# Marker increments after waits in the merge and expert phases, with a reordered step in the DVE routing chain

A Trainium2 kernel in raw Bass, reviewed for correctness before it was run.

## The reference

~~~python
import functools
import jax, jax.numpy as jnp
from jax import lax
import numpy as np
D_MODEL = 1024
BATCH = 1
SEQ = 1024
DEPTH = 1
DEC_BATCH = 1
DEC_SEQ = 64
PAST_LEN = 512
CHUNK = 64
Q_BLOCK = 128
H_FOX = 8
HD_FOX = 64
D_FOX = H_FOX * HD_FOX
D_CONV = 512
CONV_WIDTH = 31
CONV_STATE = CONV_WIDTH - 1
H_MEM = 4
HD_MEM = 128
D_MEM = H_MEM * HD_MEM
N_MEM = 256
N_BRANCH = 3
PEER_HEADS = 8
PEER_NKEYS = 128
PEER_N = PEER_NKEYS * PEER_NKEYS
PEER_DK = 256
PEER_TOPK = 16
PEER_TOK_BLOCK = 128
EPS = 1e-6
OFF_Q = 0
OFF_K = OFF_Q + D_FOX
OFF_V = OFF_K + D_FOX
OFF_F = OFF_V + D_FOX
OFF_GLU = OFF_F + H_FOX
OFF_MQ = OFF_GLU + 2 * D_CONV
OFF_G = OFF_MQ + D_MEM
IN_COLS = OFF_G + N_BRANCH * D_MODEL
kernel_name = 'fox_conformer_memory_peer_stream_step'
def rmsnorm(x, w):
    xf = x.astype(jnp.float32)
    xf = xf * lax.rsqrt(jnp.mean(xf * xf, axis=-1, keepdims=True) + EPS)
    return (xf * w.astype(jnp.float32)).astype(x.dtype)
def layernorm(x, w, b):
    xf = x.astype(jnp.float32)
    mu = jnp.mean(xf, axis=-1, keepdims=True)
    xc = xf - mu
    var = jnp.mean(xc * xc, axis=-1, keepdims=True)
    out = xc * lax.rsqrt(var + EPS) * w.astype(jnp.float32) + b.astype(jnp.float32)
    return out.astype(x.dtype)
def project_in(x, norm_w, w_in, b_f):
    N, T = x.shape[:2]
    z = rmsnorm(x, norm_w) @ w_in
    q = z[..., OFF_Q:OFF_K].reshape(N, T, H_FOX, HD_FOX)
    k = z[..., OFF_K:OFF_V].reshape(N, T, H_FOX, HD_FOX)
    v = z[..., OFF_V:OFF_F].reshape(N, T, H_FOX, HD_FOX)
    logf = jax.nn.log_sigmoid((z[..., OFF_F:OFF_GLU] + b_f).astype(jnp.float32))
    glu = z[..., OFF_GLU:OFF_MQ]
    a = glu[..., :D_CONV] * jax.nn.sigmoid(glu[..., D_CONV:])
    mq = z[..., OFF_MQ:OFF_G].reshape(N, T, H_MEM, HD_MEM)
    gates = jax.nn.sigmoid(z[..., OFF_G:].reshape(N, T, N_BRANCH, D_MODEL))
    return q, k, v, logf, a, mq, gates
def fox_block(qb, k, v, q_term, k_term, q_pos, k_pos):
    s = jnp.einsum('nqhd,nkhd->nhqk', qb, k).astype(jnp.float32) * (HD_FOX ** -0.5)
    bias = jnp.swapaxes(q_term, 1, 2)[..., :, None] + jnp.swapaxes(k_term, 1, 2)[..., None, :]
    mask = k_pos[None, :] <= q_pos[:, None]
    s = jnp.where(mask, s + bias, -jnp.inf)
    p = jax.nn.softmax(s, axis=-1).astype(v.dtype)
    return jnp.einsum('nhqk,nkhd->nqhd', p, v)
def fox_prompt(q, k, v, logf):
    N, T = q.shape[:2]
    c = jnp.cumsum(logf, axis=1)
    nb = T // Q_BLOCK
    pos = jnp.arange(T)
    qb = jnp.swapaxes(q.reshape(N, nb, Q_BLOCK, H_FOX, HD_FOX), 0, 1)
    cb = jnp.swapaxes(c.reshape(N, nb, Q_BLOCK, H_FOX), 0, 1)
    pb = pos.reshape(nb, Q_BLOCK)
    out = lax.map(lambda blk: fox_block(blk[0], k, v, blk[1], -c, blk[2], pos), (qb, cb, pb))
    return jnp.swapaxes(out, 0, 1).reshape(N, T, H_FOX, HD_FOX)
def fox_sample(q, k, v, logf, ck, cv, clogf):
    P = ck.shape[1]
    S = q.shape[1]
    clogf = clogf.astype(jnp.float32)
    cnew = jnp.cumsum(logf, axis=1)
    suffix = lax.cumsum(clogf, axis=1, reverse=True) - clogf
    k_term = jnp.concatenate([suffix, -cnew], axis=1)
    keys = jnp.concatenate([ck.astype(k.dtype), k], axis=1)
    vals = jnp.concatenate([cv.astype(v.dtype), v], axis=1)
    return fox_block(q, keys, vals, cnew, k_term, P + jnp.arange(S), jnp.arange(P + S))
def conv_branch(a, hist, w_dw, b_dw, ln_w, ln_b, w_o):
    full = jnp.concatenate([hist.astype(a.dtype), a], axis=1)
    y = lax.conv_general_dilated(full, w_dw[:, None, :], window_strides=(1,), padding='VALID',
                                 dimension_numbers=('NWC', 'WIO', 'NWC'),
                                 feature_group_count=D_CONV) + b_dw
    y = jax.nn.silu(layernorm(y, ln_w, ln_b))
    return y @ w_o, full[:, -CONV_STATE:]
def mem_kv(mem, norm_w, w_kv, k_norm_w):
    N, M = mem.shape[:2]
    m = rmsnorm(mem, norm_w) @ w_kv
    mk = rmsnorm(m[..., :D_MEM].reshape(N, M, H_MEM, HD_MEM), k_norm_w)
    mv = m[..., D_MEM:].reshape(N, M, H_MEM, HD_MEM)
    return mk, mv
def mem_branch(mq, mk, mv, w_o):
    N, T = mq.shape[:2]
    s = jnp.einsum('nqhd,nkhd->nhqk', mq, mk.astype(mq.dtype)).astype(jnp.float32) * (HD_MEM ** -0.5)
    p = jax.nn.softmax(s, axis=-1).astype(mq.dtype)
    o = jnp.einsum('nhqk,nkhd->nqhd', p, mv.astype(mq.dtype))
    return o.reshape(N, T, D_MEM) @ w_o
def peer(h, w_q, keys1, keys2, u, v):
    N, T, D = h.shape
    n = N * T
    nb = -(-n // PEER_TOK_BLOCK)
    flat = jnp.pad(h.reshape(n, D), ((0, nb * PEER_TOK_BLOCK - n), (0, 0)))
    def block(xb):
        B = xb.shape[0]
        q = (xb @ w_q).reshape(B, PEER_HEADS, 2, PEER_DK // 2)
        s1 = jnp.einsum('bhd,hkd->bhk', q[:, :, 0], keys1).astype(jnp.float32)
        s2 = jnp.einsum('bhd,hkd->bhk', q[:, :, 1], keys2).astype(jnp.float32)
        v1, i1 = lax.top_k(s1, PEER_TOPK)
        v2, i2 = lax.top_k(s2, PEER_TOPK)
        cand = (v1[..., :, None] + v2[..., None, :]).reshape(B, PEER_HEADS, PEER_TOPK * PEER_TOPK)
        cidx = (i1[..., :, None] * PEER_NKEYS + i2[..., None, :]).reshape(B, PEER_HEADS, PEER_TOPK * PEER_TOPK)
        top, pos = lax.top_k(cand, PEER_TOPK)
        idx = jnp.take_along_axis(cidx, pos, axis=-1)
        g = jax.nn.softmax(top, axis=-1).astype(xb.dtype)
        ue = u[idx]
        ve = v[idx]
        act = jax.nn.gelu(jnp.einsum('bd,bhkd->bhk', xb, ue), approximate=False)
        return jnp.einsum('bhk,bhkd->bd', g * act, ve)
    out = lax.map(block, flat.reshape(nb, PEER_TOK_BLOCK, D))
    return out.reshape(nb * PEER_TOK_BLOCK, D)[:n].reshape(N, T, D)
def layer(x, conv_hist, mk, mv, fox_fn, w):
    N, T = x.shape[:2]
    q, k, v, logf, a, mq, gates = project_in(x, w['norm1'], w['w_in'], w['b_f'])
    q = rmsnorm(q, w['fox_qn'])
    k = rmsnorm(k, w['fox_kn'])
    o_fox = fox_fn(q, k, v, logf).reshape(N, T, D_FOX) @ w['w_fox_o']
    o_conv, conv_state = conv_branch(a, conv_hist, w['w_dw'], w['b_dw'], w['ln_w'], w['ln_b'], w['w_conv_o'])
    o_mem = mem_branch(rmsnorm(mq, w['mem_qn']), mk, mv, w['w_mem_o'])
    merged = gates[:, :, 0] * o_fox + gates[:, :, 1] * o_conv + gates[:, :, 2] * o_mem
    x = x + merged @ w['w_out']
    x = x + peer(rmsnorm(x, w['norm2']), w['pq'], w['pk1'], w['pk2'], w['pu'], w['pv'])
    return x, k, v, logf, conv_state
def setup_inputs(seed: int = 0) -> dict:
    key = jax.random.key(seed)
    ks = iter(jax.random.split(key, 40))
    def nrm(shape, scale):
        return jax.random.normal(next(ks), shape, jnp.float32) * scale
    def gain(shape):
        return 1.0 + nrm(shape, 0.05)
    L = DEPTH
    return {
        'x_prompt': nrm((BATCH, SEQ, D_MODEL), 1.0),
        'x_sample': nrm((DEC_BATCH, DEC_SEQ, D_MODEL), 1.0),
        'mem_prompt': nrm((BATCH, N_MEM, D_MODEL), 1.0),
        'cache_fox_k': nrm((L, DEC_BATCH, PAST_LEN, H_FOX, HD_FOX), 1.0),
        'cache_fox_v': nrm((L, DEC_BATCH, PAST_LEN, H_FOX, HD_FOX), 1.0),
        'cache_fox_logf': jax.nn.log_sigmoid(2.5 + nrm((L, DEC_BATCH, PAST_LEN, H_FOX), 0.5)),
        'cache_conv': nrm((L, DEC_BATCH, CONV_STATE, D_CONV), 0.5),
        'cache_mem_k': nrm((L, DEC_BATCH, N_MEM, H_MEM, HD_MEM), 1.0),
        'cache_mem_v': nrm((L, DEC_BATCH, N_MEM, H_MEM, HD_MEM), 1.0),
        'norm1_w': gain((L, D_MODEL)),
        'w_in': nrm((L, D_MODEL, IN_COLS), D_MODEL ** -0.5),
        'b_forget': 2.5 + nrm((L, H_FOX), 0.5),
        'fox_q_norm': gain((L, HD_FOX)),
        'fox_k_norm': gain((L, HD_FOX)),
        'w_fox_o': nrm((L, D_FOX, D_MODEL), D_FOX ** -0.5),
        'w_dw': nrm((L, CONV_WIDTH, D_CONV), CONV_WIDTH ** -0.5),
        'b_dw': nrm((L, D_CONV), 0.02),
        'conv_ln_w': gain((L, D_CONV)),
        'conv_ln_b': nrm((L, D_CONV), 0.02),
        'w_conv_o': nrm((L, D_CONV, D_MODEL), D_CONV ** -0.5),
        'mem_norm_w': gain((L, D_MODEL)),
        'w_mem_kv': nrm((L, D_MODEL, 2 * D_MEM), D_MODEL ** -0.5),
        'mem_q_norm': gain((L, HD_MEM)),
        'mem_k_norm': gain((L, HD_MEM)),
        'w_mem_o': nrm((L, D_MEM, D_MODEL), D_MEM ** -0.5),
        'w_out': nrm((L, D_MODEL, D_MODEL), D_MODEL ** -0.5),
        'norm2_w': gain((L, D_MODEL)),
        'peer_w_q': nrm((L, D_MODEL, PEER_HEADS * PEER_DK), D_MODEL ** -0.5),
        'peer_keys1': nrm((L, PEER_HEADS, PEER_NKEYS, PEER_DK // 2), (PEER_DK // 2) ** -0.5),
        'peer_keys2': nrm((L, PEER_HEADS, PEER_NKEYS, PEER_DK // 2), (PEER_DK // 2) ** -0.5),
        'peer_u': nrm((L, PEER_N, D_MODEL), D_MODEL ** -0.5),
        'peer_v': nrm((L, PEER_N, D_MODEL), 0.3),
    }
def reference(x_prompt, x_sample, mem_prompt, cache_fox_k, cache_fox_v, cache_fox_logf, cache_conv,
              cache_mem_k, cache_mem_v, norm1_w, w_in, b_forget, fox_q_norm, fox_k_norm, w_fox_o,
              w_dw, b_dw, conv_ln_w, conv_ln_b, w_conv_o, mem_norm_w, w_mem_kv, mem_q_norm, mem_k_norm,
              w_mem_o, w_out, norm2_w, peer_w_q, peer_keys1, peer_keys2, peer_u, peer_v):
    xp = x_prompt
    xs = x_sample
    pk, pv, pf, pc, pmk, pmv = [], [], [], [], [], []
    sk, sv, sf, sc = [], [], [], []
    for l in range(DEPTH):
        w = dict(norm1=norm1_w[l], w_in=w_in[l], b_f=b_forget[l], fox_qn=fox_q_norm[l], fox_kn=fox_k_norm[l],
                 w_fox_o=w_fox_o[l], w_dw=w_dw[l], b_dw=b_dw[l], ln_w=conv_ln_w[l], ln_b=conv_ln_b[l],
                 w_conv_o=w_conv_o[l], mem_qn=mem_q_norm[l], w_mem_o=w_mem_o[l], w_out=w_out[l],
                 norm2=norm2_w[l], pq=peer_w_q[l], pk1=peer_keys1[l], pk2=peer_keys2[l],
                 pu=peer_u[l], pv=peer_v[l])
        mk_p, mv_p = mem_kv(mem_prompt, mem_norm_w[l], w_mem_kv[l], mem_k_norm[l])
        hist0 = jnp.zeros((xp.shape[0], CONV_STATE, D_CONV), xp.dtype)
        xp, k_p, v_p, f_p, c_p = layer(xp, hist0, mk_p, mv_p, fox_prompt, w)
        pk.append(k_p); pv.append(v_p); pf.append(f_p); pc.append(c_p); pmk.append(mk_p); pmv.append(mv_p)
        fox_s = functools.partial(fox_sample, ck=cache_fox_k[l], cv=cache_fox_v[l], clogf=cache_fox_logf[l])
        xs, k_s, v_s, f_s, c_s = layer(xs, cache_conv[l], cache_mem_k[l], cache_mem_v[l], fox_s, w)
        sk.append(k_s); sv.append(v_s); sf.append(f_s); sc.append(c_s)
    return (xp, xs,
            jnp.stack(pk), jnp.stack(pv), jnp.stack(pf), jnp.stack(pc), jnp.stack(pmk), jnp.stack(pmv),
            jnp.stack(sk), jnp.stack(sv), jnp.stack(sf), jnp.stack(sc))
_drawn_inputs = setup_inputs
def setup_inputs(seed=0):
    import zlib
    import numpy as np
    out = dict(_drawn_inputs(seed))
    spreads = {}
    factors = {'cache_fox_logf': 21.532,
     'fox_q_norm': 4.113,
     'b_dw': 2.803,
     'conv_ln_b': 4.258,
     'mem_q_norm': 7.335}
    for name, (base, spread) in spreads.items():
        noise = np.random.default_rng([zlib.crc32(name.encode()), seed]).standard_normal(out[name].shape)
        drawn = base * np.exp(spread * noise) if base else spread * noise
        out[name] = __import__('jax').numpy.asarray(drawn.astype(out[name].dtype))
    for name, factor in factors.items():
        out[name] = (out[name] * factor).astype(out[name].dtype)
    return out
~~~

## The kernel before

This version passed the check below.

Parts that the change does not touch are left out, as marked.

~~~python
from contextlib import ExitStack
import concourse.bass as bass
from concourse import mybir
F32 = mybir.dt.float32
U32 = mybir.dt.uint32
ALU = mybir.AluOpType
ACT = mybir.ActivationFunctionType
AX = mybir.AxisListType.X
P = 128
D = 1024
KC = D // P
SEQ = 1024
NT = SEQ // P
SAM = 64
SAMPLE = NT
PAST = 512
TOK = SEQ + P
HF, DF = 8, 64
HM, DM = 4, 128
NMEM = 256
DC = 512
CT = DC // P
CW = 31
HIST = CW - 1
NH, NK, TOPK = 8, 128, 16
NSLOT = NH * TOPK
EPS = 1e-6
MASKED = -1e30
LOWEST = -3.4e38
C_GLU = 3 * HF * DF + HF
C_MQ = C_GLU + 2 * DC
C_G = C_MQ + HM * DM
GATES = 3 * D
BANK = 512
CONV_OUT = SEQ + HIST + SAM
# ... lines 36 to 58 left out
class Chain:
    def __init__(self, eng, sem):
        self.eng, self.sem, self.n = eng, sem, 0
        self.taken = 0
    def step(self, ins):
        ins.then_inc(self.sem, 1)
        self.n = self.n + 1
# ... lines 66 to 69 left out
    def link(self, ins):
        self.step(ins)
        self.wait()
class Phase:
# ... lines 74 to 81 left out
    def sb(self, name, shape, dt=F32):
        return self.stack.enter_context(self.nc.sbuf_tensor(f"{self.tag}_{name}", shape, dt))
    def banks(self, name, n):
        return self.stack.enter_context(self.nc.psum_tensor(f"{self.tag}_{name}_ps", [P, n, BANK], F32))
    def sem(self, name):
        return self.nc.alloc_semaphore(name=f"{self.tag}_{name}")
# ... lines 88 to 138 left out
def project(nc, c, tag, x_tile, vec0, weights, chunks, tiles, xT_out=None, forget=None, a_cols=None):
    with Phase(nc, tag) as p:
# ... lines 141 to 167 left out
        s_free = [p.sem(f"bank{k}_read") for k in range(3)]
        s_open = p.sem("turn_opened")
        s_sq, s_ss, s_rs, s_rsi, s_z1 = (p.sem(f"head_{n}") for n in ("squares", "sums", "roots", "scales", "scaled"))
        s_rows = {ch.name: p.sem(f"{ch.name}_rows_ready") for ch in chunks}
# ... lines 172 to 186 left out
        with nc.Block() as block:
# ... lines 188 to 276 left out
            def _(pe):
# ... lines 278 to 283 left out
                def emit(T):
# ... lines 285 to 296 left out
                    for ch in turns:
                        pe.wait_ge(s_rows[ch.name], T.n + 1)
                        prev, back = before(ch)
                        pe.wait_ge(s_keep[prev.name], T.n + 1 - back)
                        pe.sem_inc(s_open, 1)
                        for h in range(BANK // ch.turn):
                            ins = pe.transpose(bank_of(ch)[:, h, :], rows[ch.name][:, h * ch.turn:(h + 1) * ch.turn], c.ident[:])
# ... lines 304 to 307 left out
            def _(dve):
# ... lines 309 to 314 left out
                def emit(T):
                    n = T.n
                    if not T.last:
                        N = T.next()
# ... lines 319 to 323 left out
                    for k, ch in enumerate(chunks):
                        if ch.kind == "norm":
                            m = norms.index(ch)
                            H = BANK // ch.head
# ... lines 328 to 341 left out
                            dve.wait_ge(s_z1, n_norms * n + m + 1)
                            dve.sem_inc(s_free[ch.bank], 1)
                            dve.tensor_tensor(heads(rows[ch.name][:]), heads(rows[ch.name][:]),
                                              gains[ch.name][:].unsqueeze(1).broadcast_to([P, H, ch.head]),
                                              ALU.mult).then_inc(s_rows[ch.name], 1)
                        elif ch.kind == "copy":
# ... lines 348 to 350 left out
                            dve.wait_ge(s_rows[ch.name], n + 1)
                            dve.sem_inc(s_free[ch.bank], 1)
                        elif ch.kind == "glu_gate":
                            a = next(o for o in chunks if o.name == "ga")
# ... lines 355 to 358 left out
                            dve.wait_ge(s_rows["ga"], n + 1)
                            dve.sem_inc(s_free[a.bank], 1)
                            dve.sem_inc(s_free[ch.bank], 1)
                        elif ch.kind == "forget":
                            dve.wait_ge(s_chunk[T.b], n_chunks * T.u + k + 1)
                            dve.tensor_copy(forget[:, T.n, :], pC[:, ch.bank, 0:ch.width]).then_inc(s_rows[ch.name], 1)
                            dve.wait_ge(s_rows[ch.name], n + 1)
                            dve.sem_inc(s_free[ch.bank], 1)
                dve.wait_ge(s_gain, 16 * n_norms)
                norm_x(Tile(0, 0))
                tiles(dve, emit)
def decay(nc, io, scr, c):
    NC = PAST // P
    with Phase(nc, "decay") as p:
# ... lines 373 to 394 left out
        with nc.Block() as block:
# ... lines 396 to 461 left out
            def _(dve):
                s = Chain(dve, v)
                s.step(dve.memset(zeros[:], 0.0))
                s.step(dve.memset(ones_row[:], 1.0))
                dve.wait_ge(loaded, 64)
                s.link(dve.tensor_tensor(t[:], c.forget[:], bias[:].unsqueeze(1).broadcast_to([P, NT + 1, HF]), ALU.add))
# ... lines 468 to 484 left out
def gates_and_conv(nc, io, scr, c):
    NG = GATES // BANK
    with Phase(nc, "gates") as p:
# ... lines 488 to 497 left out
        with nc.Block() as block:
# ... lines 499 to 536 left out
            def _(act):
                act.sem_inc(s_sig, NG)
                def emit(T):
                    for j in range(NG):
# ... lines 541 to 564 left out
def attention(nc, c, tag, heads, K, dh, q_cols, k_cols, v_tiles, units, loads, out):
    scale = float(dh) ** -0.5
    U = len(units)
    n_groups = sum(len(u.groups) for u in units)
    assert U * 2 % 2 == 0 and 2 * n_groups % 2 == 0
    with Phase(nc, tag) as p:
# ... lines 571 to 577 left out
        S = [p.banks(f"scores{b}", 2) for b in range(2)]
        T = p.banks("turned", 2)
        O = p.banks("out", 2)
# ... lines 581 to 583 left out
        s_pv, s_inv, s_o, s_out = p.sems("pv", 2), p.sems("scale", 2), p.sems("o", 2), p.sems("o_stored", 2)
        s_open = p.sem("sample_opened")
        n_loads = len(loads(0, 0))
        class At:
# ... lines 588 to 600 left out
        with nc.Block() as block:
# ... lines 602 to 610 left out
            def _(pe):
# ... lines 612 to 625 left out
                def rest(i, a):
                    u = a.unit
                    pe.wait_ge(s_exp[a.slot], a.before + 1)
                    for (g, used), tiles in zip(a.group, u.groups):
                        pe.wait_ge(s_kept[g], used)
                        if u.rows < P:
                            pe.sem_inc(s_open, 1)
                        for k, (vt, keys) in enumerate(tiles):
                            at = (vt - u.values[0][0]) * P
# ... lines 635 to 638 left out
                    for (g, used), tiles in zip(a.group, u.groups):
                        pe.wait_ge(s_kept[g], used + 1)
                        if u.rows < P:
                            pe.sem_inc(s_open, 1)
                        for vt, keys in tiles:
                            k = vt - u.values[0][0]
# ... lines 645 to 647 left out
                    if a.m == U - 1:
                        pe.wait_ge(s_pv[a.slot], a.before + 1)
                        pe.sem_inc(s_head[a.b], 1)
                turns(pe, scores, rest)
            def keep(eng, copy, a, g_slot):
# ... lines 653 to 725 left out
def memory_attention(nc, io, scr, c):
    M = NMEM // P
    units = [Unit(t * P, P, 0, NMEM, [(j, P) for j in range(M)], False, t) for t in range(NT)]
    units.append(Unit(SEQ, SAM, NMEM, NMEM, [(M + j, P) for j in range(M)], False, SAMPLE))
    v_p = io["mem_v_prompt"][0, 0].rearrange("(t p) h d -> h p t d", p=P)
    v_c = io["cache_mem_v"][0, 0].rearrange("(t p) h d -> h p t d", p=P)
    every = slice(None)
    attention(nc, c, "mem", HM, DM, DM, SEQ + SAM, 2 * NMEM, 2 * M, units, lambda h, b: [
        (("qT",), scr["mqT"][h, :, 0:SEQ + SAM]), (("kT", every, slice(0, NMEM)), scr["mkT"][0, h]),
        (("kT", every, slice(NMEM, 2 * NMEM)), scr["mkT"][1, h]),
        (("v", every, slice(0, M)), v_p[h]), (("v", every, slice(M, 2 * M)), v_c[h])], scr["mem"])
def merge(nc, io, scr, c):
    BK = DC // P
    with Phase(nc, "merge") as p:
        w = {n: p.sb(n, [P, BK, D]) for n in ("w_fox_o", "w_mem_o", "w_conv_o")}
        w_out = p.sb("w_out", [P, KC, D])
        gain = p.sb("norm2_gain", [P, D])
        zeros = p.sb("zeros", [P - SAM, D])
        fox, mem, y, gates, x = ([p.sb(f"{n}{b}", shape) for b in range(2)] for n, shape in (
            ("fox", [P, DC]), ("mem", [P, DC]), ("y", [P, CT, P]), ("gates", [P, GATES]), ("x", [P, D])))
        stats, mv, std, rstd = p.sb("ln_stats", [P, 6]), p.sb("ln_mean_var", [P, 2]), p.sb("ln_std", [P, 1]), p.sb("ln_scale", [P, 1])
        yn = p.sb("y_normed", [P, DC])
        turned = {n: p.sb(f"{n}_T", [P, BK, P]) for n in ("fox", "mem", "conv")}
        m, part = p.sb("merged", [P, D]), p.sb("gated_part", [P, D])
        mT = p.sb("merged_T", [P, KC, P])
        x2, h2, junk = p.sb("x2", [P, D]), p.sb("h2", [P, D]), p.sb("junk", [P, D])
        ss, root, inv = p.sb("x2_sum", [P, 1]), p.sb("x2_root", [P, 1]), p.sb("x2_scale", [P, 1])
        pY, pF, pM, pN = (p.banks(n, 1) for n in ("y_rows", "fox_T", "mem_T", "yn_T"))
        pP, pX = p.banks("products", 2), p.banks("merged_T", 2)
        s_w, s_gain, s_zero, s_zout = (p.sem(n) for n in ("w_in_sbuf", "gain_in_sbuf", "zeroed", "zeros_stored"))
        s_in, s_x2 = p.sems("tile_in_sbuf", 2), p.sems("x2_done", 2)
        s_y, s_f, s_m, s_ynT, s_mT = (p.sem(n) for n in ("y_turned", "fox_turned", "mem_turned", "yn_turned", "merged_turned"))
        s_fk, s_mk, s_silu, s_mk2 = (p.sem(n) for n in ("foxT_kept", "memT_kept", "silu", "mergedT_kept"))
        s_ln, s_std, s_yn = p.sem("ln_step"), p.sem("ln_root"), p.sem("y_normed")
        s_prod, s_used = p.sem("product"), p.sems("product_read", 2)
        s_gate, s_sq, s_root, s_h, s_h2 = (p.sem(n) for n in ("gate_step", "x2_squares", "x2_root", "h2_step", "h2"))
        s_rstd, s_x2a = p.sem("ln_scale"), p.sem("x2_first_half")
        s_x2out, s_h2out = p.sem("x2_stored"), p.sem("h2_stored")
        x_p = io["x_prompt"][0].rearrange("(t p) d -> t p d", p=P)
        y_view = scr["y"].rearrange("j p t -> p j t")
        with nc.Block() as block:
            @block.sync
            def _(sp):
                for n in ("w_fox_o", "w_mem_o", "w_conv_o"):
                    sp.dma_start(w[n][:], io[n][0].rearrange("(k p) n -> p k n", p=P)).then_inc(s_w, 16)
                sp.dma_start(w_out[:], io["w_out"][0].rearrange("(k p) n -> p k n", p=P)).then_inc(s_w, 16)
                sp.dma_start(gain[:], io["norm2_w"][0].partition_broadcast(P)).then_inc(s_gain, 16)
                sp.wait_ge(s_zero, 1)
                for n in ("x2", "h2"):
                    sp.dma_start(scr[n][SAMPLE, SAM:P, :], zeros[:]).then_inc(s_zout, 16)
                def stores(T):
                    n = SAM if T.sample else P
                    sp.wait_ge(s_x2[T.b], T.u + 1)
                    sp.dma_start(scr["x2"][T.n, 0:n, :], x2[0:n, :]).then_inc(s_x2out, 16)
                    sp.wait_ge(s_h2, T.n + 1)
                    sp.dma_start(scr["h2"][T.n, 0:n, :], h2[0:n, :]).then_inc(s_h2out, 16)
                all_tiles(sp, stores)
                sp.wait_ge(s_x2out, 16 * (NT + 1))
                sp.wait_ge(s_h2out, 16 * (NT + 1))
                sp.wait_ge(s_zout, 32)
            @block.gpsimd
            def _(pool):
                def load(T):
                    n = SAM if T.sample else P
                    b = T.b
                    pool.wait_ge(s_x2[b], T.u)
                    pool.dma_start(fox[b][0:n, :], scr["fox"][T.n, 0:n, :]).then_inc(s_in[b], 16)
                    pool.dma_start(mem[b][0:n, :], scr["mem"][T.n, 0:n, :]).then_inc(s_in[b], 16)
                    pool.dma_start(y[b][:, :, 0:n], y_view[:, :, SEQ + HIST:] if T.sample else y_view[:, :, bass.ts(T.n, P)])\
                        .then_inc(s_in[b], 16)
# ... lines 796 to 854 left out
                    act.wait_ge(s_ln, 2 * N + 2)
                    act.wait_ge(s_yn, N)
                    act.activation(std[0:n, :], mv[0:n, 1:2], ACT.Sqrt, bias=c.eps[0:n, 0:1]).then_inc(s_std, 1)
                def emit(T):
                    n, N = (SAM if T.sample else P), T.n
                    act.wait_ge(s_ynT, N + 1)
                    act.wait_ge(s_prod, 8 * N)
                    for k in range(BK):
                        ins = act.activation(turned["conv"][:, k, 0:n], pN[:, 0, k * P:k * P + n], ACT.Silu,
                                             scale=c.vec[:, V_LNW + k:V_LNW + k + 1], bias=c.vec[:, V_LNB + k:V_LNB + k + 1])
                    ins.then_inc(s_silu, 1)
                    if not T.last:
                        act.wait_ge(s_prod, 8 * N + 4)
                        keep_branches(T.next())
                    act.wait_ge(s_mT, N + 1)
                    act.wait_ge(s_prod, 8 * N)
                    act.activation(mT[:, :, 0:n], pX[:].rearrange("p a (k t) -> p (a k) t", t=P)[:, :, 0:n], ACT.Copy).then_inc(s_mk2, 1)
                    act.wait_ge(s_x2[T.b], T.u + 1)
                    act.wait_ge(s_h2, N)
                    act.wait_ge(s_sq, N)
                    act.activation(junk[0:n, :], x2[0:n, :], ACT.Square, accum_out=ss[0:n, :]).then_inc(s_sq, 1)
                    act.wait_ge(s_sq, N + 1)
                    act.activation(root[0:n, :], ss[0:n, :], ACT.Sqrt, scale=1.0 / D, bias=c.eps[0:n, 0:1]).then_inc(s_root, 1)
                keep_branches(Tile(0, 0))
                all_tiles(act, emit)
            @block.vector
            def _(dve):
                def norm_y(T):
                    n, N = (SAM if T.sample else P), T.n
                    dve.wait_ge(s_y, N + 1)
                    dve.wait_ge(s_std, N)
                    dve.bn_stats(stats[0:n, :], pY[0:n, 0, :]).then_inc(s_ln, 1)
                    dve.wait_ge(s_ln, 2 * N + 1)
                    dve.bn_aggr(mv[0:n, :], stats[0:n, :]).then_inc(s_ln, 1)
                    dve.wait_ge(s_std, N + 1)
                    dve.reciprocal(rstd[0:n, :], std[0:n, :]).then_inc(s_rstd, 1)
                    dve.wait_ge(s_rstd, N + 1)
                    dve.wait_ge(s_ynT, N)
                    dve.tensor_scalar(yn[0:n, :], pY[0:n, 0, :], mv[0:n, 0:1], rstd[0:n, 0:1], ALU.subtract, ALU.mult)\
                       .then_inc(s_yn, 1)
                def emit(T):
                    n, N, b = (SAM if T.sample else P), T.n, T.b
                    dve.wait_ge(s_in[b], 16 * n_in * (T.u + 1))
                    dve.wait_ge(s_mT, N)
                    step = 10 * N
                    for br, (g_at, use) in enumerate(((0, 0), (2, 1), (1, 2))):
                        for h in range(2):
                            cols = slice(h * BANK, (h + 1) * BANK)
                            dst = m if br == 0 else part
                            dve.wait_ge(s_prod, 8 * N + 2 * br + h + 1)
                            ins = dve.tensor_tensor(dst[0:n, cols], pP[0:n, h, :],
                                                    gates[b][0:n, g_at * D + h * BANK:g_at * D + (h + 1) * BANK], ALU.mult)
                            ins.then_inc(s_gate, 1)
                            step = step + 1
                            dve.wait_ge(s_gate, step)
                            dve.sem_inc(s_used[h], 1)
                            if br:
                                dve.tensor_tensor(m[0:n, cols], m[0:n, cols], part[0:n, cols], ALU.add).then_inc(s_gate, 1)
                                step = step + 1
                                dve.wait_ge(s_gate, step)
                    if not T.last:
                        norm_y(T.next())
                    dve.wait_ge(s_x2out, 16 * N)
                    for h in range(2):
                        cols = slice(h * BANK, (h + 1) * BANK)
                        dve.wait_ge(s_prod, 8 * N + 6 + h + 1)
                        ins = dve.tensor_tensor(x2[0:n, cols], pP[0:n, h, :], x[b][0:n, cols], ALU.add)
# ... lines 922 to 924 left out
                        else:
                            ins.then_inc(s_x2a, 1)
                            dve.wait_ge(s_x2a, N + 1)
                        dve.sem_inc(s_used[h], 1)
                    dve.wait_ge(s_root, N + 1)
                    dve.reciprocal(inv[0:n, :], root[0:n, :]).then_inc(s_h, 1)
# ... lines 931 to 937 left out
RING = 8
ROUND = 2 * TOPK
GROUP = 4
GROUPS = ROUND // GROUP
def experts(nc, io, scr, c):
    with Phase(nc, "peer") as p:
        wq = p.sb("w_q", [P, KC, NH * 2 * NK])
        keysT = p.sb("keys_T", [P, 2 * NH, NK])
        u = [p.sb(f"u_rows{k}", [P, D]) for k in range(RING)]
        v = [p.sb(f"v_rows{k}", [P, D]) for k in range(RING)]
        h2n, h2 = p.sb("h2_next", [P, D]), p.sb("h2", [P, D])
        h2T = p.sb("h2_next_T", [P, KC, P])
        x2, y = p.sb("x2", [P, D]), p.sb("y", [P, D])
        idx = p.sb("expert_idx", [P, NSLOT], U32)
        g = p.sb("expert_gate", [P, NSLOT])
        idx_slot = [p.sb(f"idx_slot{q}", [P, TOPK], U32) for q in range(2)]
        g_slot, dots, gl, wt = ([p.sb(f"{n}{q}", [P, TOPK]) for q in range(2)] for n in ("gate_slot", "dots", "gelu", "weights"))
        diag = [p.sb(f"diag{k}", [P, P]) for k in range(GROUP)]
        qs, qT = p.sb("q", [P, 2 * NK]), p.sb("q_T", [P, 2, P])
        sc, rep = p.sb("side_scores", [P, 2, NK]), p.sb("side_rest", [P, 2, NK])
        top, topi, topf = p.sb("side_top", [P, 2, TOPK]), p.sb("side_idx", [P, 2, TOPK], U32), p.sb("side_idx_f", [P, 2, TOPK])
        cand, crest = p.sb("pairs", [P, TOPK * TOPK]), p.sb("pairs_rest", [P, TOPK * TOPK])
        best, pos = p.sb("best", [P, TOPK]), p.sb("best_pos", [P, TOPK], U32)
        split, splitf = p.sb("pos_split", [P, 2, TOPK], U32), p.sb("pos_split_f", [P, 2, TOPK])
        hot, pick = p.sb("one_hot", [P, 2 * TOPK * TOPK]), p.sb("picked", [P, 2 * TOPK])
        iota = p.sb("iota", [P, TOPK])
        ebias, ex, esum, einv = p.sb("exp_bias", [P, 1]), p.sb("exps", [P, TOPK]), p.sb("exp_sum", [P, 1]), p.sb("exp_scale", [P, 1])
        acc, pQ, pQT, pS, pH = p.banks("acc", 2), p.banks("q", 1), p.banks("q_T", 1), p.banks("scores", 1), p.banks("h2_T", 2)
        s_w, s_keys, s_kturn, s_kkeep, s_iota = (p.sem(n) for n in ("wq_in_sbuf", "keys_in_sbuf", "keys_turned", "keysT_kept", "iota"))
        s_u, s_v = p.sems("u_gathered", RING), p.sems("v_gathered", RING)
        s_dot, s_sum, s_diag = p.sem("dots"), p.sem("sums"), p.sem("diagonals")
        s_gelu, s_wt = p.sem("gelu"), p.sem("weights")
        s_islot, s_gslot = p.sem("idx_copied"), p.sem("gate_copied")
        s_h2n, s_hcopy, s_hturn, s_hT = (p.sem(n) for n in ("h2_in_sbuf", "h2_copied", "h2_turned", "h2T_kept"))
        s_x2, s_init, s_y, s_yout = (p.sem(n) for n in ("x2_in_sbuf", "sum_started", "y_rows", "y_stored"))
        s_q, s_qk, s_qt, s_qtk, s_sc = (p.sem(n) for n in ("q", "q_kept", "q_turned", "qT_kept", "side_scores"))
        s_route, s_eb, s_ex, s_done = (p.sem(n) for n in ("route_step", "exp_bias", "exps", "routed"))
        s_open = p.sem("sample_opened")
        ROUTE = 26
        y_p = io["y_prompt"][0].rearrange("(t p) d -> t p d", p=P)
        def tiles(eng, before, turn, after=lambda t: None, route0=None):
            before(None, 0)
            with eng.Fori(0, NH // 2) as hp:
                turn(None, 0, hp, P)
            with eng.Fori(0, NT) as t:
                before(t, t + 1)
                with eng.Fori(0, NH // 2) as hp:
                    turn(t, t + 1, hp, P)
                after(t)
            before(SAMPLE, None)
            with eng.Fori(0, NH // 2) as hp:
                turn(SAMPLE, None, hp, SAM)
            after(SAMPLE)
        with nc.Block() as block:
            @block.sync
            def _(sp):
                for s, name in enumerate(("peer_keys1", "peer_keys2")):
                    sp.dma_start(u[s][:].rearrange("p (h d) -> p h d", h=NH), io[name][0].rearrange("h k d -> k h d")).then_inc(s_keys, 16)
                sp.dma_start(h2n[:], scr["h2"][0]).then_inc(s_h2n, 16)
                for q in range(4):
                    n = NH * 2 * NK // 4
                    sp.dma_start(wq[:, :, q * n:(q + 1) * n], io["peer_w_q"][0, :, q * n:(q + 1) * n].rearrange("(k p) n -> p k n", p=P))\
                      .then_inc(s_w, 16)
                sp.dma_start(x2[:], scr["x2"][0]).then_inc(s_x2, 16)
                with sp.Fori(0, NT) as t:
                    sp.wait_ge(s_hturn, t + 1)
                    sp.wait_ge(s_hcopy, t + 1)
                    sp.dma_start(h2n[:], scr["h2"][t + 1]).then_inc(s_h2n, 16)
                    sp.wait_ge(s_init, t + 1)
                    sp.dma_start(x2[:], scr["x2"][t + 1]).then_inc(s_x2, 16)
                    sp.wait_ge(s_y, t + 1)
                    sp.dma_start(y_p[t], y[:]).then_inc(s_yout, 16)
                sp.wait_ge(s_y, NT + 1)
                sp.dma_start(io["y_sample"][0], y[0:SAM, :]).then_inc(s_yout, 16)
                sp.wait_ge(s_yout, 16 * (NT + 1))
            @block.gpsimd
            def _(pool):
                pool.iota(iota[:], pattern=[[1, TOPK]], base=0, channel_multiplier=0,
                          allow_small_or_imprecise_dtypes=True).then_inc(s_iota, 1)
                def turn(t, r, hp, rows):
                    if t is None:
                        return
                    B = t * (NH // 2) + hp
                    for q in range(2):
                        pool.wait_ge(s_done, NH * t + 2 * hp + q + 1)
                        pool.wait_ge(s_dot, ROUND * B + TOPK * (q + 1))
                        pool.wait_ge(s_sum, ROUND * B + TOPK * (q + 1))
                        pool.tensor_copy(idx_slot[q][:], idx[:, bass.ts(2 * hp + q, TOPK)]).then_inc(s_islot, 1)
                        pool.wait_ge(s_islot, 2 * B + q + 1)
                        for j in range(TOPK):
                            k = j % RING
                            at = TOPK * q + j
                            for rows_of, table, ring, used in ((u, "peer_u", s_u, s_dot), (v, "peer_v", s_v, s_sum)):
                                pool.wait_ge(used, ROUND * B + ROUND + at - RING + 1)
                                pool.indirect_dma_start(rows_of[k][0:rows, :], None, io[table][0],
                                                        bass.IndirectOffsetOnAxis(ap=idx_slot[q][0:rows, j:j + 1], axis=0)).then_inc(ring[k], 16)
                pool.wait_ge(s_kturn, NH)
                tiles(pool, lambda t, r: None, turn)
            @block.tensor
            def _(pe):
                for h in range(NH):
                    if h == 0:
                        pe.wait_ge(s_keys, 32)
                    if h >= 2:
                        pe.wait_ge(s_kkeep, h - 1)
                    for s in range(2):
                        ins = pe.transpose(pH[:, h % 2, s * P:(s + 1) * P], u[s][:, h * P:(h + 1) * P], c.ident[:])
                    ins.then_inc(s_kturn, 1)
                pe.wait_ge(s_kkeep, NH)
                pe.wait_ge(s_w, 64)
                pe.sem_inc(s_sum, ROUND)
                def before(t, r):
                    rows = P if r is not None else SAM
                    if t is not None:
                        pe.wait_ge(s_x2, 16 * (t + 1))
                        pe.wait_ge(s_y, t)
                        for h in range(2):
                            ins = pe.matmul(acc[0:rows, h, :], c.ident[:, 0:rows], x2[:, h * BANK:(h + 1) * BANK],
                                            start=True, stop=True)
                        ins.then_inc(s_init, 1)
                    if r is not None:
                        pe.wait_ge(s_h2n, 16 * (r + 1))
                        pe.wait_ge(s_hT, r)
                        for k in range(KC):
                            ins = pe.transpose(pH[:, k // 4, (k % 4) * P:(k % 4 + 1) * P], h2n[:, k * P:(k + 1) * P], c.ident[:])
                        ins.then_inc(s_hturn, 1)
                def turn(t, r, hp, rows):
                    for q in range(2):
                        head = 2 * hp + q
                        if r is not None:
                            R = NH * r + head
# ... lines 1069 to 1078 left out
                        B = t * (NH // 2) + hp
                        for j in range(TOPK):
# ... lines 1081 to 1085 left out
                            if rows < P:
                                pe.sem_inc(s_open, 1)
                            for h in range(2):
                                ins = pe.matmul(acc[0:rows, h, :], diag[j % GROUP][0:rows, 0:rows], v[j % RING][0:rows, h * BANK:(h + 1) * BANK],
                                                start=False, stop=False, skip_group_check=True)
                            ins.then_inc(s_sum, 1)
                def route(r, q, head, part):
                    R = NH * r + head
# ... lines 1094 to 1108 left out
            def _(act):
                for h in range(NH):
                    act.wait_ge(s_kturn, h + 1)
                    act.activation(keysT[:, 2 * h:2 * h + 2, :], pH[:, h % 2, 0:2 * P].rearrange("p (s k) -> p s k", s=2), ACT.Copy)\
                       .then_inc(s_kkeep, 1)
                act.sem_inc(s_diag, ROUND)
                def before(t, r):
                    if r is not None:
# ... lines 1117 to 1119 left out
                def route(r, head, part):
                    R = NH * r + head
# ... lines 1122 to 1131 left out
                        act.wait_ge(s_done, R)
                        act.activation(ex[:], best[:], ACT.Exp, bias=ebias[:, 0:1], accum_out=esum[:]).then_inc(s_ex, 1)
                def turn(t, r, hp, rows):
                    for q in range(2):
                        head = 2 * hp + q
                        for k in range(TOPK // GROUP):
                            if t is not None:
                                B = t * (NH // 2) + hp
                                at = TOPK * q + GROUP * k
                                cols = slice(GROUP * k, GROUP * (k + 1))
                                act.wait_ge(s_dot, ROUND + ROUND * B + at + GROUP)
                                act.activation(gl[q][0:rows, cols], dots[q][0:rows, cols], ACT.Gelu).then_inc(s_gelu, 1)
                                act.wait_ge(s_wt, GROUPS * B + TOPK // GROUP * q + k + 1)
                                for j in range(GROUP):
                                    act.wait_ge(s_sum, ROUND + ROUND * B + at + j - GROUP + 1)
                                    act.activation(diag[j][0:rows, 0:rows], c.ident[0:rows, 0:rows], ACT.Copy,
                                                   scale=wt[q][0:rows, GROUP * k + j:GROUP * k + j + 1]).then_inc(s_diag, 1)
                            if r is not None and k < 2:
                                route(r, head, k)
                        if r is not None:
                            route(r, head, 2)
                tiles(act, before, turn)
            @block.vector
            def _(dve):
                dve.sem_inc(s_dot, ROUND)
                dve.wait_ge(s_iota, 1)
                def before(t, r):
                    if t is not None:
                        rows = P if r is not None else SAM
                        dve.wait_ge(s_dot, ROUND + ROUND * (NH // 2) * t)
                        dve.wait_ge(s_h2n, 16 * (t + 1))
                        dve.tensor_copy(h2[:], h2n[:]).then_inc(s_hcopy, 1)
                        dve.wait_ge(s_hcopy, t + 1)
                def route(r, head):
                    R = NH * r + head
                    s = Chain(dve, s_route)
                    s.n = ROUTE * R
                    dve.wait_ge(s_sc, R + 1)
                    s.link(dve.tensor_copy(sc[:], pS[:, 0, 0:2 * NK].rearrange("p (s k) -> p s k", s=2)))
                    for i in range(2):
                        s.step(dve.max(top[:, i, 0:8], sc[:, i, :]))
                    s.wait()
                    for i in range(2):
                        s.step(dve.match_replace(rep[:, i, :], top[:, i, 0:8], sc[:, i, :], LOWEST))
                        s.step(dve.max_index(topi[:, i, 0:8], top[:, i, 0:8], sc[:, i, :]))
                    s.wait()
                    for i in range(2):
                        s.step(dve.max(top[:, i, 8:16], rep[:, i, :]))
                    s.wait()
                    for i in range(2):
                        s.step(dve.max_index(topi[:, i, 8:16], top[:, i, 8:16], rep[:, i, :]))
                    sq = lambda ap: ap.rearrange("p (a b) -> p a b", a=TOPK)
                    s.link(dve.tensor_tensor(sq(cand[:]), top[:, 0, :].unsqueeze(2).broadcast_to([P, TOPK, TOPK]),
                                             top[:, 1, :].unsqueeze(1).broadcast_to([P, TOPK, TOPK]), ALU.add))
                    s.step(dve.tensor_copy(topf[:], topi[:]))
                    s.link(dve.max(best[:, 0:8], cand[:]))
                    s.step(dve.match_replace(crest[:], best[:, 0:8], cand[:], LOWEST))
                    s.link(dve.max_index(pos[:, 0:8], best[:, 0:8], cand[:]))
                    s.step(dve.max(best[:, 8:16], crest[:]))
                    dve.tensor_scalar(ebias[:], best[:, 0:1], -1.0, None, ALU.mult).then_inc(s_eb, 1)
                    s.wait()
                    s.link(dve.max_index(pos[:, 8:16], best[:, 8:16], crest[:]))
                    s.step(dve.tensor_scalar(split[:, 0, :], pos[:], 4, None, ALU.logical_shift_right))
                    s.link(dve.tensor_scalar(split[:, 1, :], pos[:], TOPK - 1, None, ALU.bitwise_and))
                    s.link(dve.tensor_copy(splitf[:], split[:]))
                    flat = splitf[:].rearrange("p s j -> p (s j)")
                    s.link(dve.tensor_tensor(hot[:].rearrange("p (m a) -> p m a", a=TOPK), flat.unsqueeze(2).broadcast_to([P, 2 * TOPK, TOPK]),
                                             iota[:].unsqueeze(1).broadcast_to([P, 2 * TOPK, TOPK]), ALU.is_equal))
                    hot4 = hot[:].rearrange("p (s j a) -> p s j a", s=2, a=TOPK)
                    s.link(dve.tensor_tensor(hot4, hot4, topf[:].unsqueeze(2).broadcast_to([P, 2, TOPK, TOPK]), ALU.mult))
                    s.link(dve.tensor_reduce(pick[:], hot[:].rearrange("p (m a) -> p m a", a=TOPK), AX, ALU.add))
                    if not (isinstance(r, int) and r == 0):
                        dve.wait_ge(s_islot, NH * (r - 1) + head + 1)
                    s.step(dve.scalar_tensor_tensor(idx[:, bass.ts(head, TOPK)], pick[:, 0:TOPK], float(NK), pick[:, TOPK:], ALU.mult, ALU.add))
                    dve.wait_ge(s_ex, R + 1)
                    s.link(dve.reciprocal(einv[:], esum[:]))
                    dve.tensor_scalar(g[:, bass.ts(head, TOPK)], ex[:], einv[:, 0:1], None, ALU.mult).then_inc(s_done, 1)
                    assert s.taken == ROUTE, s.taken
                def turn(t, r, hp, rows):
                    for q in range(2):
                        head = 2 * hp + q
                        if t is not None:
                            B = t * (NH // 2) + hp
                            dve.wait_ge(s_done, NH * t + head + 1)
                            dve.wait_ge(s_wt, GROUPS * B)
                            dve.tensor_copy(g_slot[q][:], g[:, bass.ts(head, TOPK)]).then_inc(s_gslot, 1)
                            dve.wait_ge(s_diag, ROUND * B + TOPK * (q + 1))
                            for j in range(TOPK):
                                k = j % RING
                                at = TOPK * q + j
                                dve.wait_ge(s_u[k], 16 * (ROUND // RING * B + 2 * q + j // RING + 1))
                                dve.tensor_tensor_reduce(u[k][0:rows, :], u[k][0:rows, :], h2[0:rows, :], 1.0, 0.0, ALU.mult, ALU.add,
                                                         dots[q][0:rows, j:j + 1]).then_inc(s_dot, 1)
                                if j % GROUP == GROUP - 1:
                                    n = j // GROUP
# ... lines 1227 to 1240 left out
OUTS = (("y_prompt", (1, SEQ, D)), ("y_sample", (1, SAM, D)),
# ... lines 1242 to 1248 left out
def build(nc, io, phases=99):
    scr = {name: nc.dram_tensor(f"scr_{name}", shape, F32).ap() for name, shape in (
# ... lines 1251 to 1254 left out
    with ExitStack() as stack:
        c = Constants()
        c.ident = stack.enter_context(nc.sbuf_tensor("identity", [P, P], F32))
        c.vec = stack.enter_context(nc.sbuf_tensor("feature_vectors", [P, V_ROWS], F32))
        c.causal = stack.enter_context(nc.sbuf_tensor("causal_mask", [P, P], F32))
        c.eps = stack.enter_context(nc.sbuf_tensor("eps", [P, 1], F32))
# ... lines 1261 to 1268 left out
def front(nc, io, scr, c, phases):
    with ExitStack() as stack:
        c.aT = stack.enter_context(nc.sbuf_tensor("conv_input_T", [P, CT, 2 * HIST + SEQ + SAM], F32))
        c.dw = stack.enter_context(nc.sbuf_tensor("conv_taps", [P, CT, CW], F32))
        c.forget = stack.enter_context(nc.sbuf_tensor("forget_logits", [P, NT + 1, HF], F32))
# ... lines 1274 to 1289 left out
        F = HF * DF
# ... lines 1291 to 1307 left out
INS = ("x_prompt", "x_sample", "mem_prompt", "cache_fox_k", "cache_fox_v", "cache_fox_logf", "cache_conv",
# ... lines 1309 to 1311 left out
def kernel(**inputs):
# ... lines 1313 to 1318 left out
    for name in INS:
        a = _np.ascontiguousarray(inputs[name])
        arrays[f"in_{name}"] = a
        io[name] = nc.dram_tensor(f"in_{name}", a.shape, _mybir.dt.from_np(a.dtype), kind="ExternalInput").ap()
    for name, shape in OUTS:
        io[name] = nc.dram_tensor(f"out_{name}", shape, F32, kind="ExternalOutput").ap()
# ... lines 1325 to 1328 left out
~~~

## The change

The change gives waits that precede certain DVE instructions and the gathers on the Pool queue a small sequencer instruction of their own. A `sem_inc` on a semaphore nobody waits on follows each such wait, so `max`, `match_replace`, `max_index`, `bn_aggr` or `indirect_dma_start` comes after an instruction that has already absorbed it. In the routing chain, the conversion of the side indices to float now runs beside the pair sums. The link after the pair sums therefore covers both, and the marker stands directly in front of `max`. The arithmetic and the number of chain steps are meant to stay as they were.

~~~diff
--- before.py
+++ after.py
@@ -758,8 +758,9 @@
         s_fk, s_mk, s_silu, s_mk2 = (p.sem(n) for n in ("foxT_kept", "memT_kept", "silu", "mergedT_kept"))
         s_ln, s_std, s_yn = p.sem("ln_step"), p.sem("ln_root"), p.sem("y_normed")
         s_prod, s_used = p.sem("product"), p.sems("product_read", 2)
         s_gate, s_sq, s_root, s_h, s_h2 = (p.sem(n) for n in ("gate_step", "x2_squares", "x2_root", "h2_step", "h2"))
+        s_open = p.sem("opened")
         s_rstd, s_x2a = p.sem("ln_scale"), p.sem("x2_first_half")
         s_x2out, s_h2out = p.sem("x2_stored"), p.sem("h2_stored")
         x_p = io["x_prompt"][0].rearrange("(t p) d -> t p d", p=P)
         y_view = scr["y"].rearrange("j p t -> p j t")
@@ -884,8 +885,9 @@
                     dve.wait_ge(s_y, N + 1)
                     dve.wait_ge(s_std, N)
                     dve.bn_stats(stats[0:n, :], pY[0:n, 0, :]).then_inc(s_ln, 1)
                     dve.wait_ge(s_ln, 2 * N + 1)
+                    dve.sem_inc(s_open, 1)
                     dve.bn_aggr(mv[0:n, :], stats[0:n, :]).then_inc(s_ln, 1)
                     dve.wait_ge(s_std, N + 1)
                     dve.reciprocal(rstd[0:n, :], std[0:n, :]).then_inc(s_rstd, 1)
                     dve.wait_ge(s_rstd, N + 1)
@@ -971,9 +973,11 @@
         s_h2n, s_hcopy, s_hturn, s_hT = (p.sem(n) for n in ("h2_in_sbuf", "h2_copied", "h2_turned", "h2T_kept"))
         s_x2, s_init, s_y, s_yout = (p.sem(n) for n in ("x2_in_sbuf", "sum_started", "y_rows", "y_stored"))
         s_q, s_qk, s_qt, s_qtk, s_sc = (p.sem(n) for n in ("q", "q_kept", "q_turned", "qT_kept", "side_scores"))
         s_route, s_eb, s_ex, s_done = (p.sem(n) for n in ("route_step", "exp_bias", "exps", "routed"))
-        s_open = p.sem("sample_opened")
+        s_open = p.sem("opened")
+        s_carry = p.sem("wait_carried")
+        s_pcarry = p.sem("pool_wait_carried")
         ROUTE = 26
         y_p = io["y_prompt"][0].rearrange("(t p) d -> t p d", p=P)
         def tiles(eng, before, turn, after=lambda t: None, route0=None):
             before(None, 0)
@@ -1028,8 +1032,9 @@
                             k = j % RING
                             at = TOPK * q + j
                             for rows_of, table, ring, used in ((u, "peer_u", s_u, s_dot), (v, "peer_v", s_v, s_sum)):
                                 pool.wait_ge(used, ROUND * B + ROUND + at - RING + 1)
+                                pool.sem_inc(s_pcarry, 1)
                                 pool.indirect_dma_start(rows_of[k][0:rows, :], None, io[table][0],
                                                         bass.IndirectOffsetOnAxis(ap=idx_slot[q][0:rows, j:j + 1], axis=0)).then_inc(ring[k], 16)
                 pool.wait_ge(s_kturn, NH)
                 tiles(pool, lambda t, r: None, turn)
@@ -1161,36 +1166,46 @@
                         dve.wait_ge(s_dot, ROUND + ROUND * (NH // 2) * t)
                         dve.wait_ge(s_h2n, 16 * (t + 1))
                         dve.tensor_copy(h2[:], h2n[:]).then_inc(s_hcopy, 1)
                         dve.wait_ge(s_hcopy, t + 1)
+                        carry()
+                def carry():
+                    dve.sem_inc(s_carry, 1)
                 def route(r, head):
                     R = NH * r + head
                     s = Chain(dve, s_route)
                     s.n = ROUTE * R
                     dve.wait_ge(s_sc, R + 1)
                     s.link(dve.tensor_copy(sc[:], pS[:, 0, 0:2 * NK].rearrange("p (s k) -> p s k", s=2)))
+                    carry()
                     for i in range(2):
                         s.step(dve.max(top[:, i, 0:8], sc[:, i, :]))
                     s.wait()
+                    carry()
                     for i in range(2):
                         s.step(dve.match_replace(rep[:, i, :], top[:, i, 0:8], sc[:, i, :], LOWEST))
                         s.step(dve.max_index(topi[:, i, 0:8], top[:, i, 0:8], sc[:, i, :]))
                     s.wait()
+                    carry()
                     for i in range(2):
                         s.step(dve.max(top[:, i, 8:16], rep[:, i, :]))
                     s.wait()
+                    carry()
                     for i in range(2):
                         s.step(dve.max_index(topi[:, i, 8:16], top[:, i, 8:16], rep[:, i, :]))
                     sq = lambda ap: ap.rearrange("p (a b) -> p a b", a=TOPK)
+                    s.step(dve.tensor_copy(topf[:], topi[:]))
                     s.link(dve.tensor_tensor(sq(cand[:]), top[:, 0, :].unsqueeze(2).broadcast_to([P, TOPK, TOPK]),
                                              top[:, 1, :].unsqueeze(1).broadcast_to([P, TOPK, TOPK]), ALU.add))
-                    s.step(dve.tensor_copy(topf[:], topi[:]))
+                    carry()
                     s.link(dve.max(best[:, 0:8], cand[:]))
+                    carry()
                     s.step(dve.match_replace(crest[:], best[:, 0:8], cand[:], LOWEST))
                     s.link(dve.max_index(pos[:, 0:8], best[:, 0:8], cand[:]))
                     s.step(dve.max(best[:, 8:16], crest[:]))
                     dve.tensor_scalar(ebias[:], best[:, 0:1], -1.0, None, ALU.mult).then_inc(s_eb, 1)
                     s.wait()
+                    carry()
                     s.link(dve.max_index(pos[:, 8:16], best[:, 8:16], crest[:]))
                     s.step(dve.tensor_scalar(split[:, 0, :], pos[:], 4, None, ALU.logical_shift_right))
                     s.link(dve.tensor_scalar(split[:, 1, :], pos[:], TOPK - 1, None, ALU.bitwise_and))
                     s.link(dve.tensor_copy(splitf[:], split[:]))
~~~

## The check

The check is the build for the chip, then a run in the instruction-level simulator with its race detector on. The run must end, and the outputs must be finite and agree with the reference within bounds. The ways it can end:

A. it passes
B. a data race: two accesses to the same memory (SBUF, PSUM or DRAM) that nothing orders, a PSUM bank conflict among them
C. a semaphore race: a wait that different increments can meet, or an increment or clear that is not ordered with a wait and can change what the wait sees
D. deadlock or hang: instructions wait on each other for ever, whether the build finds the cycle, the simulator stops, or the run times out
E. NaN or inf turns up in an output or on the way
F. wrong values: finite, but they differ from the reference by more than the check allows
G. a read of memory that was never written or still holds another tile's data, or an access out of bounds
H. the build refuses the kernel: no space, an operand or instruction that the hardware rules do not allow, or a check of the builder such as low-precision accumulation
I. the chip stops the program with an error

## The review, before the run

**Routing chain, `topi` to `topf` (the doubtful place).** In the old order the two steps `dve.max_index(topi[:, i, 8:16], ...)` were followed by `s.link(dve.tensor_tensor(sq(cand[:]), ...))`. That link waits for every step so far. Only then did `s.step(dve.tensor_copy(topf[:], topi[:]))` read `topi`.

In the new order the copy comes straight after the two `max_index` steps. Counting from the base `ROUTE * R`:

- The `sc` copy is step 1, and the first `max` pair is 2–3.
- `match_replace` and `max_index` are 4–7.
- The second `max` pair is 8–9, and `s.wait()` waits for 9.
- The `max_index` pair on `topi[:, :, 8:16]` is 10–11.
- The copy to `topf` is 12 and the pair sums are 13. The next wait is for 13.

When the copy issues, the DVE has waited only for 9, while the writers of half its source signal 10 and 11. The `carry()` stands before those writers, so it orders nothing here. `step` only adds `then_inc`; it is `link` that waits.

Nothing but program order separates this write and read. The Trainium skill's VectorE page states that the drain between DVE instructions does not make a same-engine read-after-write safe, and reports stale reads without a semaphore.

The kernel follows that rule everywhere else shown:

- `dve.wait_ge(s_rstd, N + 1)` stands between `reciprocal` and its reader.
- `act.wait_ge(s_sq, N + 1)` stands between the accumulated sum and the square root.
- `dve.wait_ge(s_hcopy, t + 1)` follows the `h2` copy.
- A `link` or `wait` separates every other dependent pair in `route`.

A race detector that needs those waits will report `topi` at the first `route`, which is head 0 of tile 0. On silicon, ranks 8–15 could be stale. They pass through `topf`, `hot4` and `pick` into the expert index.

**Other buffers in the chain.** Pair sums read only `top`, whose writers end at 9, so they are safe. `topf` is overwritten after the previous head's `hot4` link, so that reuse is safe. Step 13's link covers `topf` and `cand` before `max(best)` and `hot4`. The two `max_index` writes are disjoint, and `topi[:, i, 0:8]` is covered by the earlier wait for 7.

**Chain count.** The steps sum to 1+2+4+2+2+1+1+1+1+1+1+1+1+1+1+1+1+1+1+1 = 26, so `assert s.taken == ROUTE` still holds. Waits later in the chain keep their numbers.

**Marker semaphores.** `s_carry` receives 7 increments per route, over 8 heads and 9 routed tiles, which is 504; nine calls in `before` bring it to 513. `s_pcarry` receives 64 per turn over 36 turns, which is 2304, the same as each `s_u` counter (16 × 4 × 36). The merge `s_open` receives one per tile, 9. Each is raised by one engine and no wait reads it, so there is no ambiguous wait. The old `s_open` in `experts` is a precedent.

**Do the markers weaken a wait?** The wait precedes the `sem_inc` in the same stream, and the guarded instruction follows it. The passing version already does this in `project`, where `wait_ge(s_z1, ...)`, `sem_inc(s_free...)` and `tensor_tensor` on the rows follow one another. On Pool, the ring wait still precedes the gather, and `bn_aggr` still follows the wait for `bn_stats`.

**Build matters.** `carry` is defined after `before` but before `tiles(dve, ...)` can call it. The semaphore names take the phase tag, so `merge_opened` and `peer_opened` differ. The peer phase holds about 50 semaphores. No tile, shape or dtype changes.

**Hang and values.** No new wait exists, so no new cycle arises. If the simulator runs DVE instructions in order, the values stay right and the complaint comes from the detector.

Least trust: `s.step(dve.tensor_copy(topf[:], topi[:]))` directly after the `max_index` pair.

Chances: A 10%, B 84%, C 1%, D 1%, E 0.5%, F 1.5%, G 0.5%, H 1%, I 0.5%.

Forecast: B.

## The result

The version failed with a data race.

~~~text
RaceCondition: Single-core race (core 0)
READ(peer_side_idx) without proper synchronization with prior op WRITE(peer_side_idx) which is DVE instruction #993, but this READ is only synchronized with DVE instructions through #992.
Prior Instruction I-8409 : DVE MaxIndex out=[dt.uint32@peer_side_idx_set+8:[[32, 128], [1, 8]]] in=[dt.float32@peer_side_top_set+8:[[32, 128], [1, 8]], dt.float32@peer_side_rest_set:[[256, 128], [1, 128]]]  update:S[peer_route_step]++1
Current Instruction I-8411 : DVE TensorCopy out=[dt.float32@peer_side_idx_f_set:[[32, 128], [1, 32]]] in=[dt.uint32@peer_side_idx_set:[[32, 128], [1, 32]]]  update:S[peer_route_step]++1
~~~

## The repair

A later version passed the same check. Against the failing version:

~~~diff
--- before.py
+++ after.py
@@ -1187,26 +1187,28 @@
                     s.wait()
                     carry()
                     for i in range(2):
                         s.step(dve.max(top[:, i, 8:16], rep[:, i, :]))
                     s.wait()
                     carry()
                     for i in range(2):
                         s.step(dve.max_index(topi[:, i, 8:16], top[:, i, 8:16], rep[:, i, :]))
                     sq = lambda ap: ap.rearrange("p (a b) -> p a b", a=TOPK)
+                    s.wait()
                     s.step(dve.tensor_copy(topf[:], topi[:]))
                     s.link(dve.tensor_tensor(sq(cand[:]), top[:, 0, :].unsqueeze(2).broadcast_to([P, TOPK, TOPK]),
                                              top[:, 1, :].unsqueeze(1).broadcast_to([P, TOPK, TOPK]), ALU.add))
                     carry()
                     s.link(dve.max(best[:, 0:8], cand[:]))
                     carry()
                     s.step(dve.match_replace(crest[:], best[:, 0:8], cand[:], LOWEST))
                     s.link(dve.max_index(pos[:, 0:8], best[:, 0:8], cand[:]))
+                    carry()
                     s.step(dve.max(best[:, 8:16], crest[:]))
                     dve.tensor_scalar(ebias[:], best[:, 0:1], -1.0, None, ALU.mult).then_inc(s_eb, 1)
                     s.wait()
                     carry()
                     s.link(dve.max_index(pos[:, 8:16], best[:, 8:16], crest[:]))
                     s.step(dve.tensor_scalar(split[:, 0, :], pos[:], 4, None, ALU.logical_shift_right))
                     s.link(dve.tensor_scalar(split[:, 1, :], pos[:], TOPK - 1, None, ALU.bitwise_and))
                     s.link(dve.tensor_copy(splitf[:], split[:]))
                     flat = splitf[:].rearrange("p s j -> p (s j)")
~~~

## Which parts matter

Each of these was run through the same check:

- only the part of the repair at lines 1196 to 1196 (from `s.step(dve.tensor_copy(topf[:], topi[:]))`) of the failing version: passed the check
- only the part of the repair at lines 1204 to 1204 (from `s.step(dve.max(best[:, 8:16], crest[:]))`) of the failing version: failed with a data race, as before

## Why

The fault is the new place of one line. The failing version reads:

- `s.step(dve.max_index(topi[:, i, 8:16], top[:, i, 8:16], rep[:, i, :]))`, for `i` in 0 and 1
- `s.step(dve.tensor_copy(topf[:], topi[:]))`
- `s.link(dve.tensor_tensor(sq(cand[:]), ...))`

`step` attaches an increment and counts it. Of the chain's methods, only `link` and `wait` make the DVE wait.

Counted from the base `ROUTE * R`, the `sc` copy is step 1 and the first `max` pair is 2 and 3. The `match_replace` and `max_index` steps are 4 to 7, and the second `max` pair is 8 and 9. The `s.wait()` after that pair waits for 9. The `max_index` pair is 10 and 11, the copy is 12 and the pair sums are 13. The copy therefore issues when the DVE has waited only as far as 9. Its source, all 32 columns of `topi`, includes 16 columns written by steps 10 and 11.

The tool's message matches this. The prior instruction writes `peer_side_idx` at element offset 8 for 8 elements and reads `peer_side_rest` from offset 0. That is `topi[:, 0, 8:16]`, the `i = 0` write, step 10. The current instruction is the `TensorCopy` that reads `[1, 32]` of the same buffer. The writer is DVE instruction #993 and the read is synchronized only through #992, so the last satisfied wait ends just before this writer. By the code, the `i = 1` write (step 11) is equally unordered with the copy. The report names only the first pair.

The version before was safe because the copy stood after the pair-sum link. At that point the link had waited for 12, which covers both `max_index` steps at 10 and 11. The pair sums read `top`, not `topi`, so they needed no such wait. The move put the one reader of the new `topi` columns ahead of the wait that had covered it.

The repair's first part adds `s.wait()` directly before the copy. The DVE then waits for 11, the completion of both writers, before it reads `topi`. That is a cure, not a way to silence the check, because it waits on the producers' own increments. It also covers the part of `topi` that the message did not name. This part alone passed the check.

The second part adds a `carry()` before `s.step(dve.max(best[:, 8:16], crest[:]))`. Alone it failed with the data race as before, and the first part passed without it, so it has nothing to do with this fault. A `carry()` is `dve.sem_inc(s_carry, 1)`: it raises a counter that no wait reads and orders no data. For the same reason the other markers, on Pool, in `merge` and in `before`, are not part of the fault. They all remain in the version that passed.

Moving the copy back behind the pair-sum link would also restore the order (not run with the markers in place).

One thing stays open. The message does not say which instruction #992 is: the last `max`, or the `sem_inc` behind it if that is numbered. It does not affect the cause.

## On a chip

Harm is possible: the Trainium skill's VectorE page reports stale reads between consecutive DVE instructions without a semaphore, including a `tensor_copy` of the tail just written by the previous instruction, which is close to how the copy reads `topi[:, 1, 8:16]`, though it reads other columns first; stale second-side indices could then select wrong experts. The same page reports that one intervening DVE instruction removes the effect, so the `i = 0` pair that the tool names, with the `i = 1` `max_index` in between, is less exposed. `max_index` is not among the writers that page names as measured, and nothing here was run on a chip.

## The review in hindsight

The review was right in letter and cause. The step that decided it was numbering the chain: "When the copy issues, the DVE has waited only for 9, while the writers of half its source signal 10 and 11." With the remark that `step` only adds `then_inc` and `link` waits, this gives the pair the tool later named.

One statement goes beyond what the cited page shows.

"On silicon, ranks 8–15 could be stale" treats both sides alike. The page it cites says one intervening DVE instruction removes the staleness. The `i = 1` `max_index` stands between the `i = 0` write and the copy, so the direct exposure is on side 1. This point does not change the forecast.

## What to carry to other kernels

When an instruction is moved earlier inside a counted chain, recount which steps the last wait before it covers and compare that with the steps that write its source. On the DVE, being later in program order is not enough for a read of what an earlier DVE instruction wrote: the race detector rejected it here, and the Trainium skill's VectorE page reports stale reads for it. A `sem_inc` that no wait reads orders no data; the run with only the added marker still failed, and the run with only `s.wait()` passed.
